# Gating the expert outputs as they leave PSUM, adding the shared expert to the residual early, and moving the down-projection evacuation from ScalarE to VectorE

A Trainium2 kernel in raw Bass, reviewed for correctness before it was run.

## The reference

~~~python
import math
import jax, jax.numpy as jnp
from jax import lax
import numpy as np
D_MODEL = 1024
BATCH = 1
SEQ = 256
DEPTH = 1
CHUNK = 64
D_MIX = D_MODEL
D_CONV = D_MIX // 2
CONV_K = 3
D_SSM = D_MIX - D_CONV
SSM_HEADDIM = 64
SSM_HEADS = D_SSM // SSM_HEADDIM
SSM_GROUPS = 2
SSM_STATE = 128
SSM_CONV_K = 4
D_XBC = D_SSM + 2 * SSM_GROUPS * SSM_STATE
D_IN_PROJ = 3 * D_CONV + D_SSM + D_XBC + SSM_HEADS
N_EXPERTS = 64
TOP_K = 8
N_EXPERT_GROUPS = 8
TOPK_GROUPS = 4
D_EXPERT = 256
D_SHARED = 256
ROUTED_SCALE = 2.5
EPS = 1e-6
kernel_name = "hybrid_conv_ssd_moe_adaln_block"
def rms_norm(x, g):
    xf = x.astype(jnp.float32)
    y = xf * lax.rsqrt(jnp.mean(xf * xf, axis=-1, keepdims=True) + EPS)
    return (y * g.astype(jnp.float32)).astype(x.dtype)
def modulate(h, shift, scale):
    return h * (1 + scale[:, None, :]) + shift[:, None, :]
def causal_dwconv(u, w):
    k, ch = w.shape
    return lax.conv_general_dilated(
        u, w[:, None, :].astype(u.dtype), window_strides=(1,), padding=[(k - 1, 0)],
        dimension_numbers=("NWC", "WIO", "NWC"), feature_group_count=ch)
def segsum(a):
    cs = jnp.cumsum(a, axis=-1)
    n = a.shape[-1]
    diff = cs[..., :, None] - cs[..., None, :]
    return jnp.where(jnp.tril(jnp.ones((n, n), dtype=bool)), diff, -jnp.inf)
def ssd_chunked(xh, dt, A, Bm, Cm):
    b, s, h, p = xh.shape
    g, n = Bm.shape[-2:]
    r = h // g
    nc = s // CHUNK
    x = xh.reshape(b, nc, CHUNK, g, r, p)
    dtc = dt.reshape(b, nc, CHUNK, g, r)
    Bc = Bm.reshape(b, nc, CHUNK, g, n)
    Cc = Cm.reshape(b, nc, CHUNK, g, n)
    a = jnp.moveaxis(dtc * A.reshape(g, r), 2, -1)
    a_cs = jnp.cumsum(a, axis=-1)
    dtx = x * dtc[..., None]
    cb = jnp.einsum("bclgn,bcsgn->bcgls", Cc, Bc)
    wts = cb[:, :, :, None] * jnp.exp(segsum(a))
    y_diag = jnp.einsum("bcgrls,bcsgrp->bclgrp", wts, dtx)
    decay_l = jnp.moveaxis(jnp.exp(a_cs[..., -1:] - a_cs), -1, 2)
    states = jnp.einsum("bclgn,bclgrp->bcgrpn", Bc, dtx * decay_l[..., None])
    chunk_decay = jnp.exp(a_cs[..., -1])
    def step(prev, inp):
        st, dec = inp
        return prev * dec[..., None, None] + st, prev
    init = jnp.zeros((b, g, r, p, n), jnp.float32)
    _, prev_states = lax.scan(step, init, (jnp.moveaxis(states, 1, 0), jnp.moveaxis(chunk_decay, 1, 0)))
    prev_states = jnp.moveaxis(prev_states, 0, 1)
    out_decay = jnp.moveaxis(jnp.exp(a_cs), -1, 2)
    y_off = jnp.einsum("bclgn,bcgrpn->bclgrp", Cc, prev_states) * out_decay[..., None]
    return (y_diag + y_off).reshape(b, s, h, p)
def short_conv_mixer(gate_b, gate_c, u, w):
    return gate_b * causal_dwconv(gate_c * u, w)
def ssd_mixer(z, xbc, dt_raw, conv_w, conv_b, dt_bias, a_log, d_skip, norm_g):
    b, s, _ = z.shape
    xbc = jax.nn.silu(causal_dwconv(xbc, conv_w) + conv_b.astype(xbc.dtype))
    gn = SSM_GROUPS * SSM_STATE
    xs, Bm, Cm = jnp.split(xbc.astype(jnp.float32), [D_SSM, D_SSM + gn], axis=-1)
    dt = jax.nn.softplus(dt_raw.astype(jnp.float32) + dt_bias.astype(jnp.float32))
    A = -jnp.exp(a_log.astype(jnp.float32))
    xh = xs.reshape(b, s, SSM_HEADS, SSM_HEADDIM)
    y = ssd_chunked(xh, dt, A, Bm.reshape(b, s, SSM_GROUPS, SSM_STATE), Cm.reshape(b, s, SSM_GROUPS, SSM_STATE))
    y = y + d_skip.astype(jnp.float32)[:, None] * xh
    y = y.reshape(b, s, D_SSM) * jax.nn.silu(z.astype(jnp.float32))
    return rms_norm(y, norm_g).astype(z.dtype)
def moe_ffn(h, w_router, router_bias, we_gate, we_up, we_down, ws_gate, ws_up, ws_down):
    b, s, d = h.shape
    t = h.reshape(b * s, d)
    scores = jax.nn.sigmoid(jnp.dot(t.astype(jnp.float32), w_router.astype(jnp.float32)))
    sel = scores + router_bias.astype(jnp.float32)
    grp = sel.reshape(-1, N_EXPERT_GROUPS, N_EXPERTS // N_EXPERT_GROUPS)
    grp_score = jnp.sum(lax.top_k(grp, 2)[0], axis=-1)
    _, grp_idx = lax.top_k(grp_score, TOPK_GROUPS)
    grp_mask = jnp.any(grp_idx[..., None] == jnp.arange(N_EXPERT_GROUPS), axis=-2)
    exp_mask = jnp.repeat(grp_mask, N_EXPERTS // N_EXPERT_GROUPS, axis=-1)
    _, idx = lax.top_k(jnp.where(exp_mask, sel, -jnp.inf), TOP_K)
    w = jnp.take_along_axis(scores, idx, axis=-1)
    w = w / jnp.sum(w, axis=-1, keepdims=True) * ROUTED_SCALE
    gates = jnp.sum(jax.nn.one_hot(idx, N_EXPERTS, dtype=jnp.float32) * w[..., None], axis=1).astype(t.dtype)
    out = (jax.nn.silu(t @ ws_gate) * (t @ ws_up)) @ ws_down
    for e in range(N_EXPERTS):
        hid = jax.nn.silu(t @ we_gate[e]) * (t @ we_up[e])
        out = out + gates[:, e:e + 1] * (hid @ we_down[e])
    return out.reshape(b, s, d)
def setup_inputs(seed: int = 0) -> dict:
    key = jax.random.key(seed)
    ks = iter(jax.random.split(key, 32))
    L = DEPTH
    def nrm(shape, scale):
        return jax.random.normal(next(ks), shape, jnp.float32) * scale
    x = nrm((BATCH, SEQ, D_MODEL), 1.0)
    c = nrm((BATCH, D_MODEL), 1.0)
    w_ada = nrm((L, D_MODEL, 6 * D_MODEL), 0.5 * D_MODEL ** -0.5)
    b_ada = nrm((L, 6 * D_MODEL), 0.02)
    norm_mix_g = 1.0 + nrm((L, D_MODEL), 0.02)
    w_in = nrm((L, D_MODEL, D_IN_PROJ), D_MODEL ** -0.5)
    conv_a_w = nrm((L, CONV_K, D_CONV), CONV_K ** -0.5)
    ssm_conv_w = nrm((L, SSM_CONV_K, D_XBC), SSM_CONV_K ** -0.5)
    ssm_conv_b = nrm((L, D_XBC), 0.02)
    dt0 = jnp.exp(jax.random.uniform(next(ks), (L, SSM_HEADS), jnp.float32, math.log(1e-3), math.log(1e-1)))
    ssm_dt_bias = dt0 + jnp.log(-jnp.expm1(-dt0))
    ssm_a_log = jnp.log(jax.random.uniform(next(ks), (L, SSM_HEADS), jnp.float32, 1.0, 16.0))
    ssm_d = 1.0 + nrm((L, SSM_HEADS), 0.1)
    ssm_norm_g = 1.0 + nrm((L, D_SSM), 0.02)
    w_out = nrm((L, D_MIX, D_MODEL), D_MIX ** -0.5)
    norm_ffn_g = 1.0 + nrm((L, D_MODEL), 0.02)
    w_router = nrm((L, D_MODEL, N_EXPERTS), D_MODEL ** -0.5)
    router_bias = nrm((L, N_EXPERTS), 0.01)
    we_gate = nrm((L, N_EXPERTS, D_MODEL, D_EXPERT), D_MODEL ** -0.5)
    we_up = nrm((L, N_EXPERTS, D_MODEL, D_EXPERT), D_MODEL ** -0.5)
    we_down = nrm((L, N_EXPERTS, D_EXPERT, D_MODEL), D_EXPERT ** -0.5)
    ws_gate = nrm((L, D_MODEL, D_SHARED), D_MODEL ** -0.5)
    ws_up = nrm((L, D_MODEL, D_SHARED), D_MODEL ** -0.5)
    ws_down = nrm((L, D_SHARED, D_MODEL), D_SHARED ** -0.5)
    norm_final_g = 1.0 + nrm((D_MODEL,), 0.02)
    return {"x": x, "c": c, "w_ada": w_ada, "b_ada": b_ada, "norm_mix_g": norm_mix_g,
            "w_in": w_in, "conv_a_w": conv_a_w, "ssm_conv_w": ssm_conv_w, "ssm_conv_b": ssm_conv_b,
            "ssm_dt_bias": ssm_dt_bias, "ssm_a_log": ssm_a_log, "ssm_d": ssm_d, "ssm_norm_g": ssm_norm_g,
            "w_out": w_out, "norm_ffn_g": norm_ffn_g, "w_router": w_router, "router_bias": router_bias,
            "we_gate": we_gate, "we_up": we_up, "we_down": we_down,
            "ws_gate": ws_gate, "ws_up": ws_up, "ws_down": ws_down, "norm_final_g": norm_final_g}
def reference(x, c, w_ada, b_ada, norm_mix_g, w_in, conv_a_w, ssm_conv_w, ssm_conv_b,
              ssm_dt_bias, ssm_a_log, ssm_d, ssm_norm_g, w_out, norm_ffn_g, w_router, router_bias,
              we_gate, we_up, we_down, ws_gate, ws_up, ws_down, norm_final_g):
    gn = SSM_GROUPS * SSM_STATE
    cuts = [D_CONV, 2 * D_CONV, 3 * D_CONV, 3 * D_CONV + D_SSM, 3 * D_CONV + D_SSM + D_XBC]
    for l in range(DEPTH):
        mod = (jnp.dot(c.astype(jnp.float32), w_ada[l].astype(jnp.float32)) + b_ada[l].astype(jnp.float32)).astype(x.dtype)
        sh1, sc1, g1, sh2, sc2, g2 = jnp.split(mod, 6, axis=-1)
        h = modulate(rms_norm(x, norm_mix_g[l]), sh1, sc1)
        proj = h @ w_in[l]
        cb, cc, cu, z, xbc, dt_raw = jnp.split(proj, cuts, axis=-1)
        y_a = short_conv_mixer(cb, cc, cu, conv_a_w[l])
        y_b = ssd_mixer(z, xbc, dt_raw, ssm_conv_w[l], ssm_conv_b[l], ssm_dt_bias[l],
                        ssm_a_log[l], ssm_d[l], ssm_norm_g[l])
        x = x + g1[:, None, :] * (jnp.concatenate([y_a, y_b], axis=-1) @ w_out[l])
        h = modulate(rms_norm(x, norm_ffn_g[l]), sh2, sc2)
        x = x + g2[:, None, :] * moe_ffn(h, w_router[l], router_bias[l], we_gate[l], we_up[l], we_down[l],
                                         ws_gate[l], ws_up[l], ws_down[l])
    return rms_norm(x, norm_final_g)
_drawn_inputs = setup_inputs
def setup_inputs(seed=0):
    import zlib
    import numpy as np
    out = dict(_drawn_inputs(seed))
    spreads = {}
    factors = {}
    for name, (base, spread) in spreads.items():
        noise = np.random.default_rng([zlib.crc32(name.encode()), seed]).standard_normal(out[name].shape)
        drawn = base * np.exp(spread * noise) if base else spread * noise
        out[name] = __import__('jax').numpy.asarray(drawn.astype(out[name].dtype))
    for name, factor in factors.items():
        out[name] = (out[name] * factor).astype(out[name].dtype)
    return out
~~~

## The kernel before

This version passed the check below.

Parts that the change does not touch are left out, as marked.

~~~python
from contextlib import ExitStack
import concourse.bass as bass
from concourse import mybir
P = 128
F32 = mybir.dt.float32
BF16 = mybir.dt.bfloat16
U32 = mybir.dt.uint32
ALU = mybir.AluOpType
ACT = mybir.ActivationFunctionType
AX = mybir.AxisListType
D = 1024
KD = D // P
TT = 2
TOK = TT * P
DC = 512
DS = 512
NH = 8
HD = 64
NG = 2
HPG = NH // NG
CBLK = DC // P
XB = (DS + 2 * NG * P) // P
CK = 3
SK = 4
EPS = 1e-6
NE = 64
TOPK = 8
NGR = 8
TOPG = 4
FE = 256
FT = FE // P
ROUTED_SCALE = 2.5
NSLOT = 5
PIECE = 768
LASTP = 776
SLOTW = KD * LASTP
GU = 2 * KD * FE
FIXED = 2
WIDE, MIXED, NARROW, PAIR = "wide", "mixed", "narrow", "pair"
UNITS = [[PAIR, NARROW, MIXED],
# ... lines 41 to 54 left out
KIND = [kind for unit in UNITS for kind in unit]
NPOS = len(KIND)
UNIT_OF = [i for i, unit in enumerate(UNITS) for _ in unit]
FIRST_POS = [UNIT_OF.index(i) for i in range(len(UNITS))]
ROWS = {WIDE: [128], MIXED: [96, 32], NARROW: [64], PAIR: [32, 32]}
EXPERTS = []
# ... lines 61 to 64 left out
PROC = [q for qs in EXPERTS for q in qs]
POS_OF = [p for q in range(NE) for p in range(NPOS) if q in EXPERTS[p]]
SLOT, USE = [2, 0, 1, 4, 3], [1] * NSLOT
# ... lines 68 to 70 left out
ROWS_OF = [ROWS[KIND[p]][EXPERTS[p].index(q)] for q, p in enumerate(POS_OF)]
N_ROWS = {rows: ROWS_OF[FIXED:].count(rows) for rows in (128, 96, 64, 32)}
N_OVER = {rows: sum(n for more, n in N_ROWS.items() if more > rows) for rows in N_ROWS}
RANK = [N_OVER[ROWS_OF[q]] + ROWS_OF[FIXED:q].count(ROWS_OF[q]) for q in range(FIXED, NE)]
MAXE = max(len([q for p in range(NPOS) if UNIT_OF[p] == i for q in EXPERTS[p]]) for i in range(len(UNITS)))
NCOL = 4
SLOT_COL = 256
PICK_COL = 320
BIG = 100000.0
R_CA, R_CS, R_CB, R_NG, R_NM = 0, CK * CBLK, CK * CBLK + SK * XB, CK * CBLK + SK * XB + XB, 56
R_BA = R_NM + KD
R_END = R_BA + 2 * KD
A, I, O, S = "ada", "in", "out", "shared"
LOADS = [(A, 0, 0), (A, 1, 1), (A, 2, 2), (I, 3, 3), (I, 2, 0), (A, 3, 1), (A, 4, 2), (I, 1, 1), (A, 5, 2),
         (I, 0, 3), (A, 6, 2), (O, 0, 0), (O, 1, 1), (A, 7, 2), (S, 0, 3), (A, 8, 2)]
ADA_COLS = 2 * D
ADA_K = [(0, 3), (3, 6), (6, 8)]
OUT_K = [(0, 6), (6, 8)]
OUT_ORDER = [4, 5, 6, 7, 2, 3, 0, 1]
ORDER = [21, 22, 23, 18, 19, 20, 16, 17, 12, 13, 14, 15, 8, 9, 10, 11, 6, 7, 4, 5, 2, 3, 0, 1]
CONVS = [5, 6, 7, 2, 3, 4, 0, 1]
LATE = 384
NQ = len(ORDER)
QB = 5
# ... lines 95 to 100 left out
def build(nc, x, c, w_ada, b_ada, norm_mix_g, w_in, conv_a_w, ssm_conv_w, ssm_conv_b, ssm_dt_bias,
          ssm_a_log, ssm_d, ssm_norm_g, w_out, norm_ffn_g, w_router, router_bias, we_gate, we_up,
          we_down, ws_gate, ws_up, ws_down, norm_final_g, out):
    with ExitStack() as ctx:
        def sb(name, shape, dt=F32):
            return ctx.enter_context(nc.sbuf_tensor(name, shape, dt))
        def sem(name):
            return ctx.enter_context(nc.semaphore(name))
        ring = sb("ring", [P, NSLOT - 1, SLOTW])
        X = sb("X", [P, TT, D])
        hT_at = nc.sbuf_base
        hT = sb("hT", [P, KD, TOK])
        MOD = sb("MOD", [P, 6 * D])
# ... lines 114 to 126 left out
        WR = sb("WR", [P, KD, NE])
        slotsp = WR[:, 0:4, :].rearrange("p (s k) n -> p s (k n)", s=2)
        slotsm = WR[:, 4:8, :].rearrange("p (s k) n -> p s (k n)", s=2)
        COL = sb("COL", [P, R_END])
# ... lines 131 to 141 left out
        RT = sb("RT", [P, TT, NE, NCOL], BF16)
# ... lines 143 to 158 left out
        PS = ctx.enter_context(nc.psum_tensor("PS", [P, 8, 512], F32))
        o = [0]
        def part(n):
            o[0] += n
            return arena[:, o[0] - n:o[0]]
        XPf = part(XB * 260)
        XP = XPf.rearrange("p (b n) -> p b n", b=XB)
        CU = XPf[:, 0:CBLK * TOK].rearrange("p (b n) -> p b n", b=CBLK)
        CB = XPf[:, CBLK * TOK:2 * CBLK * TOK].rearrange("p (b n) -> p b n", b=CBLK)
        XC = part(XB * TOK).rearrange("p (b n) -> p b n", b=XB)
        SZ = part(CBLK * TOK).rearrange("p (b n) -> p b n", b=CBLK)
        CC = part(CBLK * 258).rearrange("p (b n) -> p b n", b=CBLK)
        DTX = part(TT * DS).rearrange("p (t n) -> p t n", t=TT)
        prm = DTX[0:R_END, 0, 0:P]
        Ef = part(3 * NH * P)
        E = Ef.rearrange("p (h v n) -> p v h n", v=3, h=NH)
        YC = part(KD * TOK).rearrange("p (b n) -> p b n", b=KD)
        CBT = part(3 * NG * P).rearrange("p (v g n) -> p v g n", v=3, g=NG)
        XN = YC.rearrange("p b n -> p (b n)").rearrange("p (t n) -> p t n", t=TT)
        T1 = Ef[:, 0:2 * D].rearrange("p (t n) -> p t n", t=TT)
        SQ = Ef[:, 0:CBLK * TOK].rearrange("p (b n) -> p b n", b=CBLK)
        RSB = Ef[:, CBLK * TOK:CBLK * TOK + 2 * TOK].rearrange("p (b n) -> p b n", b=2)
        AB = MOD[:, 0:TT * NH * P].rearrange("p (t h n) -> p t h n", t=TT, h=NH)
        mod1 = Ef[:, 0:512]
        dtrow = Ef[:, 1024:1024 + TOK]
        o[0] = 0
        o[0] = 2 * TT * D
        SG = part(2 * FE).rearrange("p (b n) -> p b n", b=2)
        HID = part(2 * FE).rearrange("p (b n) -> p b n", b=2)
        HTT = part(2 * FE).rearrange("p (b n) -> p b n", b=2)
        y_at = arena_at + 4 * o[0]
        o[0] += 2 * D
        XTf = part(2 * KD * 256)
        XT = XTf.rearrange("p (b k n) -> p b k n", b=2, k=KD)
        scratch_at = o[0]
        H2P = arena[:, 0:2 * D].rearrange("p (t n) -> p t n", t=TT)
        SH = XTf[:, 0:TT * D].rearrange("p (t n) -> p t n", t=TT)
        Y = nc.alloc_sbuf_tensor_at("Y", [P, D], F32, offset=y_at)
        G = nc.alloc_sbuf_tensor_at("G", [P, 2, TT, 256], F32, offset=gffn_at)
        mod4_at = hT_at + 4 * (KD * TOK + 4 * D)
        SCAT = nc.alloc_sbuf_tensor_at("SCAT", [P, 2, TOK], F32, offset=mod4_at)
        onehot = nc.alloc_sbuf_tensor_at("onehot", [P, TT, MAXE, P], BF16, offset=arena_at + 4 * scratch_at)
        ring4 = nc.alloc_sbuf_tensor_at("ring4", [P, GU + FT * D], F32, offset=hT_at)
        o[0] = scratch_at
        W64 = TT * NE
        score = part(W64).rearrange("p (t e) -> p t e", t=TT)
        sel = part(W64).rearrange("p (t e) -> p t e", t=TT)
        msel = part(W64).rearrange("p (t e) -> p t e", t=TT)
        maskf = part(W64).rearrange("p (t e) -> p t e", t=TT)
        gates = part(W64).rearrange("p (t e) -> p t e", t=TT)
        top8 = part(TT * NGR * 8).rearrange("p (t g j) -> p t g j", t=TT, g=NGR)
# ... lines 210 to 293 left out
        shT_ready = sem("shT_ready")
        sy_ps = sem("sy_ps")
        sh_ready = sem("sh_ready")
        cur_copied = sem("cur_copied")
# ... lines 298 to 305 left out
        order_ps = sem("order_ps")
        order_ready = sem("order_ready")
        xT_ps = sem("xT_ps")
        xT_act = sem("xT_act")
        xT_dve = sem("xT_dve")
        gu_done = sem("gu_done")
        sg_ready = sem("sg_ready")
        hid_ready = sem("hid_ready")
        hidT_ps = sem("hidT_ps")
        hidT_ready = sem("hidT_ready")
        down_ps = sem("down_ps")
        y_ready = sem("y_ready")
        scat_ready = sem("scat_ready")
        summed = sem("summed")
        more_cap = sem("more_cap")
        more_cap_ps = sem("more_cap_ps")
        more_loaded = sem("more_loaded")
        more_onehot = sem("more_onehot")
        more_slot_ps = sem("more_slot_ps")
        more_slot = sem("more_slot")
        more_xT_ps = sem("more_xT_ps")
        more_xT = sem("more_xT")
        more_gu = sem("more_gu")
        more_sg = sem("more_sg")
        more_hid = sem("more_hid")
        more_hidT_ps = sem("more_hidT_ps")
        more_hidT = sem("more_hidT")
        more_down_ps = sem("more_down_ps")
        more_y = sem("more_y")
        more_scat = sem("more_scat")
        more_done = sem("more_done")
        fin_ss = sem("fin_ss")
        fin_ms = sem("fin_ms")
        fin_std = sem("fin_std")
# ... lines 340 to 344 left out
        block = ctx.enter_context(nc.Block())
        def bank(b):
            return PS[:, b, :]
        def ada_w(n):
# ... lines 349 to 358 left out
        def gu_cols(w, k, c=None):
            cols = w[:, :, k, :].rearrange("p a (n c) -> p a c n", c=FT)
            return cols if c is None else cols[:, :, c, :]
        def parts_before(p):
            return sum(2 if kind in (WIDE, MIXED) else 1 for kind in KIND[:p])
        def unit_cols(i):
# ... lines 365 to 385 left out
        def of_unit(i):
            return [q for p in range(FIRST_POS[i], FIRST_POS[i] + len(UNITS[i])) for q in EXPERTS[p]]
        def halves(p):
            return 2 if KIND[p] in (WIDE, MIXED) else 1
        def y_part(y, p, h):
            c0 = 512 * (halves(p) - 1 - h)
            return y[:, c0:c0 + 512]
        @block.sync
        def _(sp):
# ... lines 395 to 443 left out
            for q in range(FIXED, NE):
# ... lines 445 to 456 left out
                if before is not None:
                    if q - 1 >= NSLOT:
                        sp.wait_ge(down_ps, parts_before(POS_OF[PROC[q - 1 - NSLOT]] + 1))
                    elif SLOT[q - 1] == slot_of(load_no(S, 0)):
                        sp.wait_ge(sy_ps, TT)
                    load_down(SLOT[q - 1], we_down[0, before], down_loaded[SLOT[q - 1]])
                before = e
            sp.wait_ge(down_ps, parts_before(POS_OF[PROC[NE - 1 - NSLOT]] + 1))
            load_down(SLOT[NE - 1], we_down[0, before], down_loaded[SLOT[NE - 1]])
            sp.wait_ge(order_ready, 2)
# ... lines 467 to 480 left out
        def _(pool):
# ... lines 482 to 487 left out
            pool.affine_select(out=ident[:], in_=ident[:], compare_op=ALU.not_equal, fill=1.0, base=0,
                               pattern=[[-1, P]], channel_multiplier=1).then_inc(ident_ready, 1)
            pool.memset(MOD[:, 2 * D:6 * D], 0.0).then_inc(mod_zero, 1)
            link(pool.memset(ones[:], 1.0))
            link(pool.affine_select(out=tri[:], in_=ones[:], compare_op=ALU.is_ge, fill=0.0, base=0,
# ... lines 493 to 550 left out
        def _(act):
# ... lines 552 to 566 left out
            for t in range(TT):
                act.activation(XN[:, t, :], X[:, t, :], ACT.Square, accum_out=small[:, t:t + 1]).then_inc(ss_ready, 1)
            act.wait_ge(ms_ready, 1)
            act.activation(small[:, 4:6], small[:, 2:4], ACT.Sqrt).then_inc(std_ready, 1)
            act.wait_ge(rstd_ready, 1)
            act.wait_ge(ss_ready, TT)
            for t in range(TT):
                act.activation(XN[:, t, :], X[:, t, :], ACT.Copy, scale=small[:, 6 + t:7 + t]).then_inc(xn_ready, 1)
            act.dma_start(hrow[:, 0, :], ssm_dt_bias[0].partition_broadcast(P)).then_inc(hrow_in, 16)
            act.dma_start(hrow[:, 1, :], ssm_a_log[0].partition_broadcast(P)).then_inc(hrow_in, 16)
            act.wait_ge(prm_ps, 1)
            act.copy(COL[:], PS[:, 7, 0:R_END]).then_inc(col_ready, 1)
            act.wait_ge(xnT_ps, 1)
            for b in range(4):
                act.copy(hT[:, 2 * b:2 * b + 2, :].rearrange("p k n -> p (k n)"), bank(2 + b)).then_inc(xnT_ready, 1)
            act.wait_ge(mod_zero, 1)
            act.dma_start(MOD[0:1, 2 * D:6 * D], b_ada[0:1, 2 * D:6 * D]).then_inc(bada_in, 16)
            act.wait_ge(ab1_ready, 1)
            act.wait_ge(xnT_ready, 4)
# ... lines 586 to 609 left out
            for q, m in enumerate(ORDER):
# ... lines 611 to 614 left out
                if m >= 16:
                    act.copy(XP[:, m - 16, SK - 1:SK - 1 + TOK], src).then_inc(proj_evac, 1)
                elif m >= 12:
                    act.activation(SZ[:, m - 12, :], src, ACT.Silu).then_inc(proj_evac, 1)
                elif m >= 8:
                    act.copy(CU[:, m - 8, :], src).then_inc(proj_evac, 1)
                elif m >= 4:
                    act.copy(CC[:, m - 4, CK - 1:CK - 1 + TOK], src).then_inc(proj_evac, 1)
                else:
                    act.copy(CB[:, m, :], src).then_inc(proj_evac, 1)
                if q == 11:
                    for b in CONVS:
# ... lines 627 to 631 left out
                if q == 22:
                    act.wait_ge(yms_ready, 1)
                    act.activation(RSB[:, 0, :], RSB[:, 0, :], ACT.Sqrt).then_inc(ystd_ready, 1)
            def copy_mod_rows(rows):
                for r in rows:
                    act.wait_ge(modrow_ps, r + 1)
                    act.copy(MOD[:, 2 * D + 512 * r:2 * D + 512 * r + 512],
                             bank(r % 2)).then_inc(modrow_ready, 1)
            copy_mod_rows(range(6))
            def shared_silu(t):
                act.wait_ge(sgu_ps, t + 1)
                act.activation(SG[:, t, :], PS[:, 6 - 2 * t, 0:FE], ACT.Silu).then_inc(ssg_ready, 1)
            for t in range(TT):
                act.wait_ge(x2_ready, 2 * t + 2)
                act.activation(DTX[:, 0:2, :].rearrange("p t n -> p (t n)"), X[:, t, :], ACT.Square,
                               accum_out=small[:, t:t + 1]).then_inc(ss_ready, 1)
                act.wait_ge(ms_ready, t + 2)
                act.activation(small[:, 4 + t:5 + t], small[:, 2 + t:3 + t], ACT.Sqrt).then_inc(std_ready, 1)
                if t == 1:
                    copy_mod_rows(range(6, 8))
                act.wait_ge(h2_ready, t + 1)
                act.wait_ge(h2T_ps, t + 1)
                act.copy(hT[:, 0:4, t * P:(t + 1) * P], PS[:, 2 + 2 * t, :].rearrange("p (k n) -> p k n", k=4))
                act.copy(hT[:, 4:8, t * P:(t + 1) * P],
                         PS[:, 3 + 2 * t, :].rearrange("p (k n) -> p k n", k=4)).then_inc(h2T_ready, 1)
            act.wait_ge(logit_ps, TT)
# ... lines 658 to 660 left out
            def shared_hT(t):
                act.wait_ge(shT_ps, t + 1)
                act.copy(HTT[:, t, :], PS[:, 5, 0:FE]).then_inc(shT_ready, 1)
            shared_hT(0)
            shared_silu(1)
            shared_hT(1)
            def copy_xT(i, pairs):
                for j in pairs:
                    if j % 2 == 0:
                        _, w = unit_cols(i)
                        act.wait_ge(xT_ps, 4 * i + j + 1)
                        act.copy(XT[:, i % 2, 2 * j:2 * j + 2, 0:w],
                                 bank(xt_bank(4 * i + j)).rearrange("p (k n) -> p k n", k=2)[:, :, 0:w]).then_inc(xT_act, 1)
            def silu_gate(p):
                w = FE // 2 * halves(p)
                act.wait_ge(gu_done, p + 1)
                if p:
                    act.wait_ge(hid_ready, p)
                act.activation(SG[:, p % 2, 0:w], PS[:, 6, 0:w], ACT.Silu).then_inc(sg_ready, 1)
            def copy_hidT(p):
                w = FE // 2 * halves(p)
                act.wait_ge(hidT_ps, p + 1)
                act.copy(HTT[:, p % 2, 0:w], PS[:, 7, 0:w]).then_inc(hidT_ready, 1)
            def y_copy(p, h):
                act.wait_ge(down_ps, parts_before(p) + h + 1)
                act.copy(y_part(Y, p, h), bank(5)).then_inc(y_ready, 1)
            copy_xT(0, range(4))
            silu_gate(0)
            copy_hidT(0)
            for p in range(NPOS):
                if p + 1 < NPOS:
                    silu_gate(p + 1)
                else:
                    act.activation(small[:, 15:16], ident[:, 0:1], ACT.Sqrt)
                for pairs in gather_steps(p):
                    copy_xT(UNIT_OF[p] + 1, pairs)
                y_copy(p, 0)
                if p + 1 < NPOS:
                    copy_hidT(p + 1)
                if halves(p) == 2:
                    y_copy(p, 1)
            over = act.value_load(oflag[0:1, 0:1], min_val=0, max_val=1)
            with act.If(over > 0):
                for r in range(2):
                    with act.Fori(0, NE) as e:
                        for half in range(2):
                            act.wait_ge(more_xT_ps, e * 2 + (2 * NE * r + half + 1))
                            act.copy(XTf[:, 512 * half:512 * half + 512], bank(4)).then_inc(more_xT, 1)
                        act.wait_ge(more_gu, e + (NE * r + 1))
                        act.activation(SG[:, 0, :], PS[:, 6, 0:FE], ACT.Silu).then_inc(more_sg, 1)
                        act.wait_ge(more_hidT_ps, e + (NE * r + 1))
                        act.copy(HTT[:, 0, :], PS[:, 7, 0:FE]).then_inc(more_hidT, 1)
                        for half in range(2):
                            act.wait_ge(more_down_ps, e * 2 + (2 * NE * r + half + 1))
                            act.copy(Y[:, 512 * half:512 * half + 512], bank(5)).then_inc(more_y, 1)
            with act.Else():
                act.nop()
            for t in range(TT):
                act.wait_ge(fin_ss, t + 1)
                act.activation(SH[:, t, :], X[:, t, :], ACT.Square, accum_out=small[:, t:t + 1]).then_inc(ss_ready, 1)
                act.wait_ge(fin_ms, t + 1)
                act.activation(small[:, 4 + t:5 + t], small[:, 2 + t:3 + t], ACT.Sqrt).then_inc(fin_std, 1)
        @block.vector
        def _(dve):
            counts = {}
            def signal(ins, s):
                ins.then_inc(s, 1)
                counts[id(s)] = counts.get(id(s), 0) + 1
                return counts[id(s)]
            def link(ins, s=None):
                s = dve_step if s is None else s
                dve.wait_ge(s, signal(ins, s))
            def ada(j):
# ... lines 734 to 736 left out
                dve.wait_ge(loaded[slot_of(n)], loaded_count(n))
                dst = MOD[:, ADA_COLS * (j // 3):ADA_COLS * (j // 3) + ADA_COLS]
                for k in range(k0, k1):
                    ins = dve.scalar_tensor_tensor(out=dst, in0=w[:, k - k0, :], scalar=ccol[:, k:k + 1], in1=dst,
                                                   op0=ALU.mult, op1=ALU.add)
                    link(ins, ada_acc if k == k1 - 1 else None)
            dve.wait_ge(ss_ready, TT)
            link(dve.tensor_scalar(small[:, 2:4], small[:, 0:2], 1.0 / D, EPS, ALU.mult, ALU.add), ms_ready)
            dve.wait_ge(std_ready, 1)
            link(dve.reciprocal(small[:, 6:8], small[:, 4:6]), rstd_ready)
            dve.wait_ge(ada_used, 3)
            dve.tensor_copy(mod1, bank(1)).then_inc(mod1_ready, 1)
            dve.wait_ge(modcol_ps, 1)
            dve.wait_ge(col_ready, 1)
# ... lines 751 to 759 left out
            dve.wait_ge(consts, 1)
            link(dve.tensor_reduce(lastcols[:], ident[:].rearrange("p (g n) -> p n g", g=4)[:, 32 - NH:32, :], AX.X,
                                   ALU.add))
            dve.wait_ge(dtrow_ps, 1)
# ... lines 764 to 886 left out
            ada(8)
            dve.wait_ge(modrow_ready, 2)
            for t in range(TT):
                for h in range(2):
# ... lines 891 to 896 left out
                if t == 0:
                    dve.wait_ge(gains_in, 16 * 3)
                    dve.wait_ge(modrow_ready, 6)
                    link(dve.scalar_tensor_tensor(out=MOD[:, 4 * D:5 * D], in0=MOD[:, 4 * D:5 * D], scalar=1.0, in1=gffn[:],
                                                  op0=ALU.add, op1=ALU.mult))
# ... lines 902 to 958 left out
            def decode(i):
# ... lines 960 to 962 left out
                ps = PS[:, 7, SLOT_COL:SLOT_COL + n * NCOL].rearrange("p (e c) -> p e c", e=n)
                dve.tensor_scalar(tokf[:, cols], ps[:, :, 0], float(TOK), None, ALU.add).then_inc(slot_ready, 1)
                dve.tensor_reduce(gate[:, cols], ps[:, :, 1:4], AX.X, ALU.add).then_inc(slot_ready, 1)
            def sort_experts():
                ncol, kcol, rank, more, cap = (keycol[0:NE, i:i + 1] for i in range(5))
# ... lines 968 to 996 left out
            def copy_xT(i, pairs):
                for j in pairs:
                    if j % 2 == 1:
                        _, w = unit_cols(i)
                        dve.wait_ge(xT_ps, 4 * i + j + 1)
                        dve.tensor_copy(XT[:, i % 2, 2 * j:2 * j + 2, 0:w],
                                        bank(xt_bank(4 * i + j)).rearrange("p (k n) -> p k n", k=2)[:, :, 0:w]
                                        ).then_inc(xT_dve, 1)
            def hidden(p):
                w = FE // 2 * halves(p)
                dve.wait_ge(sg_ready, p + 1)
                dve.scalar_tensor_tensor(out=HID[:, p % 2, 0:w], in0=SG[:, p % 2, 0:w], scalar=gate[:, p:p + 1],
                                         in1=PS[:, 6, w:2 * w], op0=ALU.mult, op1=ALU.mult).then_inc(hid_ready, 1)
            def scatter_matrix(p):
                if p >= 2:
                    dve.wait_ge(summed, p - 1)
                dve.tensor_scalar(SCAT[:, p % 2, :], tokrow, tokf[:, p:p + 1], None,
                                  ALU.is_equal).then_inc(scat_ready, 1)
            sort_experts()
            shared_hidden(1)
            gather_matrix(0)
            overflow_flag()
            link(dve.tensor_tensor(gates, score, maskf, ALU.mult))
            link(dve.tensor_reduce(grank[:, :, 0:1], gates, AX.X, ALU.add))
            link(dve.reciprocal(grank[:, :, 0:1], grank[:, :, 0:1]))
            for t in range(TT):
                link(dve.tensor_scalar(gates[:, t, :], gates[:, t, :], grank[:, t, 0:1], ROUTED_SCALE,
                                       ALU.mult, ALU.mult))
            for part_no in range(3):
                rt = RT[:, :, :, 1 + part_no]
                link(dve.tensor_copy(rt, gates), rt_ready)
# ... lines 1028 to 1037 left out
            for p in range(NPOS):
                i, place = UNIT_OF[p], p - FIRST_POS[UNIT_OF[p]]
                if place == 0:
                    dve.wait_ge(slot_ready, 2 * (i + 1))
                if p + 1 < NPOS:
                    if UNIT_OF[p + 1] > i:
                        dve.wait_ge(slot_ready, 2 * (i + 2))
                    hidden(p + 1)
                if place == 0 and i + 1 < len(UNITS):
                    decode(i + 1)
                for part_no, pairs in enumerate(gather_steps(p)):
                    copy_xT(i + 1, pairs)
                    if part_no == 0:
                        scatter_matrix(p)
                if place == 1 and i + 2 < len(UNITS):
                    gather_matrix(i + 2)
                    one_hots(i + 2)
            over = dve.value_load(oflag[0:1, 0:1], min_val=0, max_val=1)
            with dve.If(over > 0):
                dve.wait_ge(summed, NPOS)
                dve.tensor_copy(capb[0:NE, :], keycol[0:NE, 4:5].to_broadcast([NE, P])).then_inc(more_cap, 1)
                dve.wait_ge(more_cap_ps, 1)
                for t in range(TT):
                    dve.tensor_tensor(rankm[:, t, :], rankm[:, t, :], PS[:, 7, 0:NE], ALU.subtract).then_inc(more_cap, 1)
                dve.wait_ge(more_cap, 1 + TT)
                dve.memset(small[:, 13:14], 0.0).then_inc(more_done, 1)
                for r in range(2):
                    if r:
                        dve.tensor_scalar(rankm[:], rankm[:], float(-P), None, ALU.add).then_inc(more_cap, 1)
                        dve.wait_ge(more_cap, 2 + TT)
                    with dve.Fori(0, NE) as e:
# ... lines 1069 to 1072 left out
                                              ALU.is_equal).then_inc(more_onehot, 1)
                        dve.tensor_copy(rtcur[:, :, 0:1, :], RT[:, :, bass.ds(e, 1), :]).then_inc(more_onehot, 1)
                        dve.wait_ge(more_slot_ps, e + (NE * r + 1))
                        dve.tensor_scalar(tokf[:, 0:1], PS[:, 7, 0:1], float(TOK), None, ALU.add).then_inc(more_slot, 1)
                        dve.tensor_reduce(gate[:, 0:1], PS[:, 7, 1:4], AX.X, ALU.add).then_inc(more_slot, 1)
                        dve.wait_ge(more_slot, e * 2 + (2 * NE * r + 2))
                        dve.tensor_scalar(SCAT[:, 0, :], tokrow, tokf[:, 0:1], None,
                                          ALU.is_equal).then_inc(more_scat, 1)
                        dve.wait_ge(more_sg, e + (NE * r + 1))
                        dve.scalar_tensor_tensor(out=HID[:, 0, :], in0=SG[:, 0, :], scalar=gate[:, 0:1],
                                                 in1=PS[:, 6, FE:2 * FE], op0=ALU.mult,
                                                 op1=ALU.mult).then_inc(more_hid, 1)
                        dve.wait_ge(more_done, e + (NE * r + 2))
            with dve.Else():
                dve.nop()
            dve.wait_ge(summed, NPOS)
            dve.wait_ge(modrow_ready, 8)
            for t in range(TT):
                link(dve.tensor_tensor(SH[:, t, :].rearrange("p (a n) -> p a n", a=2), PS[:, 2 * t:2 * t + 2, :],
                                       MOD[:, 5 * D:6 * D].rearrange("p (a n) -> p a n", a=2), ALU.mult))
                link(dve.tensor_tensor(X[:, t, :], X[:, t, :], SH[:, t, :], ALU.add), fin_ss)
            for t in range(TT):
                dve.wait_ge(ss_ready, 2 * TT + t + 1)
                link(dve.tensor_scalar(small[:, 2 + t:3 + t], small[:, t:t + 1], 1.0 / D, EPS, ALU.mult, ALU.add),
                     fin_ms)
                dve.wait_ge(fin_std, t + 1)
                link(dve.reciprocal(small[:, 8 + t:9 + t], small[:, 4 + t:5 + t]))
                link(dve.scalar_tensor_tensor(out=X[:, t, :], in0=X[:, t, :], scalar=small[:, 8 + t:9 + t],
                                              in1=gfin[:], op0=ALU.mult, op1=ALU.mult), out_ready)
        @block.tensor
        def _(pe):
            pe.wait_ge(ident_ready, 1)
            pe.wait_ge(params_in, 16 * 6)
            pe.transpose(PS[:, 7, 0:R_END], prm, ident[0:R_END, 0:R_END]).then_inc(prm_ps, 1)
            def ada_rows(part_no):
                n = load_no(A, part_no)
# ... lines 1109 to 1119 left out
            for k in range(KD):
                for t in range(TT):
                    m = pe.transpose(PS[:, 2 + k // 2, (k % 2) * TOK + t * P:(k % 2) * TOK + t * P + P],
                                     XN[:, t, k * P:(k + 1) * P], ident[:])
            m.then_inc(xnT_ps, 1)
            ada_rows(2)
            pe.wait_ge(mod1_ready, 1)
            for q in range(4):
                m = pe.matmul(PS[:, 0, q:2 * KD:4], mod1[:, q * P:(q + 1) * P], ident[:, 0:P:32], start=True, stop=True)
            m.then_inc(modcol_ps, 1)
            n3 = load_no(I, 3)
# ... lines 1131 to 1221 left out
            def mod_rows(r):
                c0 = 2 * D + 512 * r
                pe.wait_ge(ada_acc, 3 * (r // 4 + 1))
                if r >= 2:
                    pe.wait_ge(modrow_ready, r - 1)
                pe.matmul(bank(r % 2), ones[:], MOD[:, c0:c0 + 512], start=True, stop=True).then_inc(modrow_ps, 1)
            pe.wait_ge(y_used, CBLK)
            for r in range(4):
# ... lines 1230 to 1277 left out
            def shared_down(t):
                pe.wait_ge(shT_ready, t + 1)
                w = down_w(slot_of(ns))
                for h in range(2):
                    for cc in range(FT):
                        m = pe.matmul(bank(2 * t + h), HTT[:, t, cc * P:(cc + 1) * P], w[:, cc, 512 * h:512 * h + 512],
                                      start=(cc == 0), stop=(cc == FT - 1))
                m.then_inc(sy_ps, 1)
            def slot_values(i):
                pe.wait_ge(onehot_ready, 2 * sum(len(of_unit(j)) for j in range(i + 1)))
# ... lines 1288 to 1345 left out
            def hidden_transposes(p):
                pe.wait_ge(hid_ready, p + 1)
                for cc in range(halves(p)):
                    m = pe.transpose(PS[:, 7, cc * P:(cc + 1) * P], HID[:, p % 2, cc * P:(cc + 1) * P], ident[:])
                m.then_inc(hidT_ps, 1)
            def down(p, half):
                if half == 0:
                    pe.wait_ge(hidT_ready, p + 1)
                    for q in EXPERTS[p]:
                        pe.wait_ge(down_loaded[SLOT[q]], 16 * USE[q])
                pe.wait_ge(y_ready, parts_before(p) + half)
                w = [down_w(SLOT[q]) for q in EXPERTS[p]]
                for cc in range(FT):
                    if KIND[p] == WIDE:
                        m = pe.matmul(bank(5), HTT[:, p % 2, cc * P:(cc + 1) * P],
                                      w[0][:, cc, 512 * half:512 * half + 512], start=(cc == 0), stop=(cc == FT - 1))
                    elif KIND[p] == MIXED:
                        for r0, r1, u in ((0, 32, 0), (32, 64, 0), (64, 96, 0), (96, 128, 1)):
                            m = pe.matmul(PS[r0:r1, 5, :], HTT[:, p % 2, cc * P + r0:cc * P + r1],
                                          w[u][:, cc, 512 * half:512 * half + 512], start=(cc == 0),
                                          stop=(cc == FT - 1))
                    elif KIND[p] == NARROW:
                        for c in range(2):
                            m = pe.matmul(PS[64 * c:64 * c + 64, 5, :], HTT[:, p % 2, 64 * cc:64 * cc + 64],
                                          w[0][:, cc, 512 * c:512 * c + 512], start=(cc == 0), stop=(cc == FT - 1))
                    else:
                        for g in range(4):
                            c, sub = g // 2, g % 2
                            m = pe.matmul(PS[32 * g:32 * g + 32, 5, :],
                                          HTT[:, p % 2, 64 * cc + 32 * sub:64 * cc + 32 * sub + 32],
                                          w[sub][:, cc, 512 * c:512 * c + 512], start=(cc == 0), stop=(cc == FT - 1))
                m.then_inc(down_ps, 1)
            def add_up(p):
                pe.wait_ge(y_ready, parts_before(p + 1))
                pe.wait_ge(scat_ready, p + 1)
                for t in range(TT):
                    for c in range(2):
                        if halves(p) == 2:
                            m = pe.matmul(bank(2 * t + c), SCAT[:, p % 2, t * P:(t + 1) * P], y_part(Y, p, c),
                                          start=False, stop=True, skip_group_check=True)
                        else:
                            m = pe.matmul(bank(2 * t + c), SCAT[64 * c:64 * c + 64, p % 2, t * P:(t + 1) * P],
                                          Y[64 * c:64 * c + 64, 0:512], start=False, stop=True,
                                          skip_group_check=True)
                m.then_inc(summed, 1)
            h2_transposes(0)
            for r in range(6, 8):
                mod_rows(r)
            pe.wait_ge(gains_in, 16 * 3)
            logits(0)
            pe.wait_ge(loaded[slot_of(ns)], loaded_count(ns))
            shared_gate_up(0, range(0, 1))
            h2_transposes(1)
            shared_gate_up(0, range(1, 2))
            logits(1)
# ... lines 1401 to 1404 left out
            pe.matmul(PS[:, 7, 0:NE], trib[:], maskb[:, 0, :], start=True, stop=True)
            pe.matmul(PS[:, 7, NE:2 * NE], trib[:], maskb[:, 1, :], start=True, stop=False)
            pe.matmul(PS[:, 7, NE:2 * NE], onesb[:], maskb[:, 0, :], start=False, stop=True)
            pe.matmul(PS[:, 7, 2 * NE:3 * NE], onesb[:], maskb[:, 0, :], start=True, stop=False)
            pe.matmul(PS[:, 7, 2 * NE:3 * NE], onesb[:], maskb[:, 1, :], start=False, stop=True)
            pe.matmul(PS[0:NE, 7, 3 * NE:3 * NE + 2], maskb[:, 0, :], onesb[:, 0:2], start=True, stop=False)
            pe.matmul(PS[0:NE, 7, 3 * NE:3 * NE + 2], maskb[:, 1, :], onesb[:, 0:2], start=False,
                      stop=True).then_inc(rank_ps, 1)
            shared_gate_up(1, range(1, 2))
# ... lines 1414 to 1417 left out
            shared_hidden_transposes(0)
            pe.wait_ge(modrow_ready, 8)
            shared_down(0)
            shared_hidden_transposes(1)
# ... lines 1422 to 1460 left out
            with pe.If(over > 0):
                pe.wait_ge(more_cap, 1)
                pe.matmul(PS[:, 7, 0:NE], capb[0:NE, :], ident[0:NE, 0:NE], start=True, stop=True).then_inc(more_cap_ps, 1)
                for r in range(2):
                    with pe.Fori(0, NE) as e:
# ... lines 1466 to 1490 left out
                        for half in range(2):
                            if half:
                                pe.wait_ge(more_y, e * 2 + (2 * NE * r + 1))
                            for cc in range(FT):
                                m = pe.matmul(bank(5), HTT[:, 0, cc * P:(cc + 1) * P],
                                              down_w(0)[:, cc, 512 * half:512 * half + 512], start=(cc == 0),
                                              stop=(cc == FT - 1))
                            m.then_inc(more_down_ps, 1)
                        pe.wait_ge(more_y, e * 2 + (2 * NE * r + 2))
                        pe.wait_ge(more_scat, e + (NE * r + 1))
                        for t in range(TT):
# ... lines 1502 to 1508 left out
_INS = ["x", "c", "w_ada", "b_ada", "norm_mix_g", "w_in", "conv_a_w", "ssm_conv_w", "ssm_conv_b", "ssm_dt_bias",
        "ssm_a_log", "ssm_d", "ssm_norm_g", "w_out", "norm_ffn_g", "w_router", "router_bias", "we_gate", "we_up",
        "we_down", "ws_gate", "ws_up", "ws_down", "norm_final_g"]
_OUTS = [((1, 256, 1024), "float32")]
def kernel(**inputs):
# ... lines 1514 to 1519 left out
    for name in _INS:
        a = _np.ascontiguousarray(inputs[name])
        arrays[f"in_{name}_dram"] = a
        args.append(nc.dram_tensor(f"in_{name}_dram", a.shape, _mybir.dt.from_np(a.dtype), kind="ExternalInput").ap())
    for i, (shape, dtype) in enumerate(_OUTS):
        dt = _mybir.dt.from_np(_np.dtype(dtype))
        args.append(nc.dram_tensor(f"out_{i}_dram", shape, dt, kind="ExternalOutput").ap())
# ... lines 1527 to 1530 left out
~~~

## The change

The MoE tail used to keep shared and routed sums together in PSUM banks 0 to 3, then multiply by the AdaLN gate and add the residual once every expert was done. This version multiplies each expert output by the gate while VectorE copies it out of bank 5, so the sum in banks 0 to 3 arrives already gated. The shared expert's gated output is added to `X` at position 0, and the routed accumulation then starts afresh in the same banks. The final step becomes one add of PSUM to `X`, and ScalarE loses the Y copies.

~~~diff
--- before.py
+++ after.py
@@ -191,10 +191,12 @@
         XTf = part(2 * KD * 256)
         XT = XTf.rearrange("p (b k n) -> p b k n", b=2, k=KD)
         scratch_at = o[0]
         H2P = arena[:, 0:2 * D].rearrange("p (t n) -> p t n", t=TT)
+        GS = arena[:, 2 * D:4 * D].rearrange("p (t n) -> p t n", t=TT)
         SH = XTf[:, 0:TT * D].rearrange("p (t n) -> p t n", t=TT)
         Y = nc.alloc_sbuf_tensor_at("Y", [P, D], F32, offset=y_at)
+        gpair = nc.alloc_sbuf_tensor_at("gpair", [P, 512], F32, offset=y_at + 4 * D)
         G = nc.alloc_sbuf_tensor_at("G", [P, 2, TT, 256], F32, offset=gffn_at)
         mod4_at = hT_at + 4 * (KD * TOK + 4 * D)
         SCAT = nc.alloc_sbuf_tensor_at("SCAT", [P, 2, TOK], F32, offset=mod4_at)
         onehot = nc.alloc_sbuf_tensor_at("onehot", [P, TT, MAXE, P], BF16, offset=arena_at + 4 * scratch_at)
@@ -314,8 +316,10 @@
         hidT_ps = sem("hidT_ps")
         hidT_ready = sem("hidT_ready")
         down_ps = sem("down_ps")
         y_ready = sem("y_ready")
+        gpair_ready = sem("gpair_ready")
+        shared_added = sem("shared_added")
         scat_ready = sem("scat_ready")
         summed = sem("summed")
         more_cap = sem("more_cap")
         more_cap_ps = sem("more_cap_ps")
@@ -680,26 +684,18 @@
             def copy_hidT(p):
                 w = FE // 2 * halves(p)
                 act.wait_ge(hidT_ps, p + 1)
                 act.copy(HTT[:, p % 2, 0:w], PS[:, 7, 0:w]).then_inc(hidT_ready, 1)
-            def y_copy(p, h):
-                act.wait_ge(down_ps, parts_before(p) + h + 1)
-                act.copy(y_part(Y, p, h), bank(5)).then_inc(y_ready, 1)
             copy_xT(0, range(4))
             silu_gate(0)
             copy_hidT(0)
             for p in range(NPOS):
                 if p + 1 < NPOS:
                     silu_gate(p + 1)
-                else:
-                    act.activation(small[:, 15:16], ident[:, 0:1], ACT.Sqrt)
                 for pairs in gather_steps(p):
                     copy_xT(UNIT_OF[p] + 1, pairs)
-                y_copy(p, 0)
                 if p + 1 < NPOS:
                     copy_hidT(p + 1)
-                if halves(p) == 2:
-                    y_copy(p, 1)
             over = act.value_load(oflag[0:1, 0:1], min_val=0, max_val=1)
             with act.If(over > 0):
                 for r in range(2):
                     with act.Fori(0, NE) as e:
@@ -709,13 +705,11 @@
                         act.wait_ge(more_gu, e + (NE * r + 1))
                         act.activation(SG[:, 0, :], PS[:, 6, 0:FE], ACT.Silu).then_inc(more_sg, 1)
                         act.wait_ge(more_hidT_ps, e + (NE * r + 1))
                         act.copy(HTT[:, 0, :], PS[:, 7, 0:FE]).then_inc(more_hidT, 1)
-                        for half in range(2):
-                            act.wait_ge(more_down_ps, e * 2 + (2 * NE * r + half + 1))
-                            act.copy(Y[:, 512 * half:512 * half + 512], bank(5)).then_inc(more_y, 1)
             with act.Else():
                 act.nop()
+            act.activation(small[:, 15:16], ident[:, 0:1], ACT.Sqrt)
             for t in range(TT):
                 act.wait_ge(fin_ss, t + 1)
                 act.activation(SH[:, t, :], X[:, t, :], ACT.Square, accum_out=small[:, t:t + 1]).then_inc(ss_ready, 1)
                 act.wait_ge(fin_ms, t + 1)
@@ -1011,8 +1005,18 @@
                 if p >= 2:
                     dve.wait_ge(summed, p - 1)
                 dve.tensor_scalar(SCAT[:, p % 2, :], tokrow, tokf[:, p:p + 1], None,
                                   ALU.is_equal).then_inc(scat_ready, 1)
+            def gated(p, h):
+                g = MOD[:, 5 * D + 512 * h:5 * D + 512 * h + 512] if halves(p) == 2 else gpair[:]
+                dve.wait_ge(down_ps, parts_before(p) + h + 1)
+                dve.tensor_tensor(y_part(Y, p, h), bank(5), g, ALU.mult).then_inc(y_ready, 1)
+            def add_shared():
+                dve.wait_ge(sy_ps, TT)
+                for t in range(TT):
+                    link(dve.tensor_tensor(GS[:, t, :].rearrange("p (a n) -> p a n", a=2), PS[:, 2 * t:2 * t + 2, :],
+                                           MOD[:, 5 * D:6 * D].rearrange("p (a n) -> p a n", a=2), ALU.mult))
+                    link(dve.tensor_tensor(X[:, t, :], X[:, t, :], GS[:, t, :], ALU.add), shared_added)
             sort_experts()
             shared_hidden(1)
             gather_matrix(0)
             overflow_flag()
@@ -1048,11 +1052,19 @@
                 for part_no, pairs in enumerate(gather_steps(p)):
                     copy_xT(i + 1, pairs)
                     if part_no == 0:
                         scatter_matrix(p)
+                if p == 0:
+                    dve.wait_ge(modrow_ready, 8)
+                    dve.tensor_copy(gpair[0:64, :], MOD[0:64, 5 * D:5 * D + 512]).then_inc(gpair_ready, 1)
+                    dve.tensor_copy(gpair[64:128, :], MOD[64:128, 5 * D + 512:6 * D]).then_inc(gpair_ready, 1)
+                    dve.wait_ge(gpair_ready, 2)
+                    add_shared()
                 if place == 1 and i + 2 < len(UNITS):
                     gather_matrix(i + 2)
                     one_hots(i + 2)
+                for h in range(halves(p)):
+                    gated(p, h)
             over = dve.value_load(oflag[0:1, 0:1], min_val=0, max_val=1)
             with dve.If(over > 0):
                 dve.wait_ge(summed, NPOS)
                 dve.tensor_copy(capb[0:NE, :], keycol[0:NE, 4:5].to_broadcast([NE, P])).then_inc(more_cap, 1)
@@ -1081,17 +1093,20 @@
                         dve.wait_ge(more_sg, e + (NE * r + 1))
                         dve.scalar_tensor_tensor(out=HID[:, 0, :], in0=SG[:, 0, :], scalar=gate[:, 0:1],
                                                  in1=PS[:, 6, FE:2 * FE], op0=ALU.mult,
                                                  op1=ALU.mult).then_inc(more_hid, 1)
+                        for half in range(2):
+                            cols = slice(512 * half, 512 * half + 512)
+                            dve.wait_ge(more_down_ps, e * 2 + (2 * NE * r + half + 1))
+                            dve.tensor_tensor(Y[:, cols], bank(5), MOD[:, 5 * D + 512 * half:5 * D + 512 * half + 512],
+                                              ALU.mult).then_inc(more_y, 1)
                         dve.wait_ge(more_done, e + (NE * r + 2))
             with dve.Else():
                 dve.nop()
             dve.wait_ge(summed, NPOS)
-            dve.wait_ge(modrow_ready, 8)
             for t in range(TT):
-                link(dve.tensor_tensor(SH[:, t, :].rearrange("p (a n) -> p a n", a=2), PS[:, 2 * t:2 * t + 2, :],
-                                       MOD[:, 5 * D:6 * D].rearrange("p (a n) -> p a n", a=2), ALU.mult))
-                link(dve.tensor_tensor(X[:, t, :], X[:, t, :], SH[:, t, :], ALU.add), fin_ss)
+                link(dve.tensor_tensor(X[:, t, :].rearrange("p (a n) -> p a n", a=2), PS[:, 2 * t:2 * t + 2, :],
+                                       X[:, t, :].rearrange("p (a n) -> p a n", a=2), ALU.add), fin_ss)
             for t in range(TT):
                 dve.wait_ge(ss_ready, 2 * TT + t + 1)
                 link(dve.tensor_scalar(small[:, 2 + t:3 + t], small[:, t:t + 1], 1.0 / D, EPS, ALU.mult, ALU.add),
                      fin_ms)
@@ -1377,16 +1392,18 @@
                 m.then_inc(down_ps, 1)
             def add_up(p):
                 pe.wait_ge(y_ready, parts_before(p + 1))
                 pe.wait_ge(scat_ready, p + 1)
+                if p == 0:
+                    pe.wait_ge(shared_added, TT)
                 for t in range(TT):
                     for c in range(2):
                         if halves(p) == 2:
                             m = pe.matmul(bank(2 * t + c), SCAT[:, p % 2, t * P:(t + 1) * P], y_part(Y, p, c),
-                                          start=False, stop=True, skip_group_check=True)
+                                          start=(p == 0), stop=True, skip_group_check=True)
                         else:
                             m = pe.matmul(bank(2 * t + c), SCAT[64 * c:64 * c + 64, p % 2, t * P:(t + 1) * P],
-                                          Y[64 * c:64 * c + 64, 0:512], start=False, stop=True,
+                                          Y[64 * c:64 * c + 64, 0:512], start=(p == 0), stop=True,
                                           skip_group_check=True)
                 m.then_inc(summed, 1)
             h2_transposes(0)
             for r in range(6, 8):
~~~

## The check

The check is the build for the chip, then a run in the instruction-level simulator with its race detector on. The run must end, and the outputs must be finite and agree with the reference within bounds. The ways it can end:

A. it passes
B. a data race: two accesses to the same memory (SBUF, PSUM or DRAM) that nothing orders, a PSUM bank conflict among them
C. a semaphore race: a wait that different increments can meet, or an increment or clear that is not ordered with a wait and can change what the wait sees
D. deadlock or hang: instructions wait on each other for ever, whether the build finds the cycle, the simulator stops, or the run times out
E. NaN or inf turns up in an output or on the way
F. wrong values: finite, but they differ from the reference by more than the check allows
G. a read of memory that was never written or still holds another tile's data, or an access out of bounds
H. the build refuses the kernel: no space, an operand or instruction that the hardware rules do not allow, or a check of the builder such as low-precision accumulation
I. the chip stops the program with an error

## The review, before the run

**Banks 0 to 3.** PE writes them in `shared_down`; VectorE now reads them in `add_shared` after `dve.wait_ge(sy_ps, TT)`. `shared_down` raises `sy_ps` once per `t`, so 2 meets TT. PE overwrites only after `pe.wait_ge(shared_added, TT)`, and the two linked adds give exactly 2.

At `p == 0` the kind is PAIR, so each bank 2t+c gets one matmul with `start=True`. That clears the bank's written bits and overwrites, as the Trainium skill's PSUM page describes for `first_mm`. All later positions accumulate. The shared sum is then only in `X`, so it is neither lost nor counted twice.

**Gate columns.** `down(p, half)` computes output columns 512·half. `y_part` stores half 0 at 512 and half 1 at 0, and `add_up` reads through the same function. `gated` uses `5 * D + 512 * h`, which matches the output column rather than the storage column. For NARROW and PAIR, partitions 0–63 hold columns 0–511 and 64–127 hold 512–1023; `gpair` is built that way. The overflow path uses plain order for both `Y` and the gate.

**Bank 5 and Y.** `gated` waits for the same `down_ps` counts as the old ScalarE copy. `down` waits `y_ready` at `parts_before(p) + half`; each part still increments once, from one engine in order. Y write against an older `add_up` read rests on the same PE order as before.

**Lost ScalarE waits.** ScalarE no longer waits on `down_ps`, which used to protect HTT. `copy_hidT(p)` still waits for `hidden_transposes(p)`. The old ScalarE order places that in the PE stream after every `down(p-2, …)`, so in-order matmul completion covers the reuse of `HTT[:, p % 2]`. `y_ready` is also no longer raised by ScalarE itself. Bank 6 stays covered through `sg_ready` and `hid_ready`, and `down` waits `hidT_ready` itself. `slot_values(1)` shares bank 7 with the hidT copy at position 0, where no `y_ready` could have protected it, so an explicit wait very probably exists in the omitted lines.

**Deadlock.** VectorE reaches `gated(p, 0)` after `hidden(p+1)`, `decode`, `copy_xT` and `scatter_matrix(p)`. ScalarE formerly did `silu_gate(p+1)` and its even `copy_xT` before `y_copy(p, 0)`, so PE must already issue those gate/up matmuls and those gathers before it needs `y_ready`. The scatter's `summed >= p-1` needs only `add_up(p-2)`, whose Y parts come from earlier VectorE trips. A cycle would need an odd-only gather, or a `slot_values`, issued after `down(p, 1)`; the old ScalarE order makes that unlikely.

**Memory.** FFN arena offsets in floats: `H2P` 0–2047, `GS` 2048–4095, `SG` from 4096. Y is 5632–6655 and `gpair` 6656–7167, inside the 2·D reserved. `gpair` overlaps the old `DTX` scratch, whose ScalarE squares feed the second norm and so precede it. `GS` overlaps `XC`, whose readers feed the out projection. `MOD[:, 5D:6D]` is outside `ring4` (MOD 0–4D) and `SCAT` (4D to 4D+512). It is fully written once `modrow_ready` is 8, which is waited for before `gpair` is built.

**X.** `add_shared` writes it after the second norm's readers, because logits and routing depend on them. The final add reads it in place after a linked wait.

**ScalarE tail.** The square overwrites `SH`, which is XT storage. It waits for `fin_ss`, issued after `summed >= NPOS`, so PE has finished with XT. The Sqrt warm-up writes only column 15 of `small`.

**Overflow.** Per expert, `more_hid`, two `more_down_ps`/`more_y` pairs and `more_done` match PE's waits.

**Operands and numerics.** Each new `tensor_tensor` that reads PSUM has one PSUM input and one SBUF input. Everything is fp32, and gating before a one-hot scatter only reorders rounding.

**Least trust:** the omitted PE loop, meaning the order of gathers and `slot_values` against `down(p, 1)`, and any bank-7 ordering that came through ScalarE's `y_ready`.

A 0.79, B 0.07, C 0.02, D 0.05, E 0.01, F 0.03, G 0.01, H 0.02, I 0.00

Forecast: A.

## The result

The version passed the check. It also gave the right result on a Trainium2 chip.

## An earlier try

An earlier version of this change failed with a data race:

~~~text
RaceCondition: Single-core race (core 0)
WRITE(arena) without proper synchronization with prior op READ(arena) which is PE instruction #504, but this WRITE is only synchronized with PE instructions through #494.
Prior Instruction I-5752 :  PE Matmult wait:S[gu_loaded1]>=64 out=[dt.float32@PS_set+3072:[[4096, 32], [1, 512]]] in=[dt.float32@ring_set+12416:[[24832, 128], [2048, 2], [1, 2], [2, 128]], dt.float32@arena_set+7808:[[13352, 128], [1, 32]]] start_tensor_calc=True stop_tensor_calc=False tile_size=(128, 32) tile_position=(0, 0) 
Current Instruction I-4314 : DVE TensorTensor wait:S[sy_ps]>=2 out=[dt.float32@arena_set+7208:[[13352, 128], [1, 1024]]] in=[dt.float32@PS_set:[[4096, 128], [1, 1024]], dt.float32@MOD_set+5120:[[6144, 128], [1, 1024]]] op=AluOpType.mult  update:S[dve_step]++1
~~~

From that version to this one:

~~~diff
--- before.py
+++ after.py
@@ -186,18 +186,19 @@
         SG = part(2 * FE).rearrange("p (b n) -> p b n", b=2)
         HID = part(2 * FE).rearrange("p (b n) -> p b n", b=2)
         HTT = part(2 * FE).rearrange("p (b n) -> p b n", b=2)
         y_at = arena_at + 4 * o[0]
         o[0] += 2 * D
         XTf = part(2 * KD * 256)
         XT = XTf.rearrange("p (b k n) -> p b k n", b=2, k=KD)
         scratch_at = o[0]
         H2P = arena[:, 0:2 * D].rearrange("p (t n) -> p t n", t=TT)
+        GS = arena[:, 2 * D:4 * D].rearrange("p (t n) -> p t n", t=TT)
         SH = XTf[:, 0:TT * D].rearrange("p (t n) -> p t n", t=TT)
         Y = nc.alloc_sbuf_tensor_at("Y", [P, D], F32, offset=y_at)
         gpair = nc.alloc_sbuf_tensor_at("gpair", [P, 512], F32, offset=y_at + 4 * D)
         G = nc.alloc_sbuf_tensor_at("G", [P, 2, TT, 256], F32, offset=gffn_at)
         mod4_at = hT_at + 4 * (KD * TOK + 4 * D)
         SCAT = nc.alloc_sbuf_tensor_at("SCAT", [P, 2, TOK], F32, offset=mod4_at)
         onehot = nc.alloc_sbuf_tensor_at("onehot", [P, TT, MAXE, P], BF16, offset=arena_at + 4 * scratch_at)
         ring4 = nc.alloc_sbuf_tensor_at("ring4", [P, GU + FT * D], F32, offset=hT_at)
         o[0] = scratch_at
@@ -1006,21 +1007,21 @@
                 dve.tensor_scalar(SCAT[:, p % 2, :], tokrow, tokf[:, p:p + 1], None,
                                   ALU.is_equal).then_inc(scat_ready, 1)
             def gated(p, h):
                 g = MOD[:, 5 * D + 512 * h:5 * D + 512 * h + 512] if halves(p) == 2 else gpair[:]
                 dve.wait_ge(down_ps, parts_before(p) + h + 1)
                 dve.tensor_tensor(y_part(Y, p, h), bank(5), g, ALU.mult).then_inc(y_ready, 1)
             def add_shared():
                 dve.wait_ge(sy_ps, TT)
                 for t in range(TT):
-                    link(dve.tensor_tensor(T1[:, t, :].rearrange("p (a n) -> p a n", a=2), PS[:, 2 * t:2 * t + 2, :],
+                    link(dve.tensor_tensor(GS[:, t, :].rearrange("p (a n) -> p a n", a=2), PS[:, 2 * t:2 * t + 2, :],
                                            MOD[:, 5 * D:6 * D].rearrange("p (a n) -> p a n", a=2), ALU.mult))
-                    link(dve.tensor_tensor(X[:, t, :], X[:, t, :], T1[:, t, :], ALU.add), shared_added)
+                    link(dve.tensor_tensor(X[:, t, :], X[:, t, :], GS[:, t, :], ALU.add), shared_added)
             sort_experts()
             shared_hidden(1)
             gather_matrix(0)
             overflow_flag()
             link(dve.tensor_tensor(gates, score, maskf, ALU.mult))
             link(dve.tensor_reduce(grank[:, :, 0:1], gates, AX.X, ALU.add))
             link(dve.reciprocal(grank[:, :, 0:1], grank[:, :, 0:1]))
             for t in range(TT):
                 link(dve.tensor_scalar(gates[:, t, :], gates[:, t, :], grank[:, t, 0:1], ROUTED_SCALE,
~~~

## Which parts matter

Each of these was run through the same check:

- the change without its part at lines 1052 to 1055 (from `if place == 1 and i + 2 < len(UNITS):`) of the kernel before: deadlocked ("DeadlockException: Deadlock detected! / simulate(): machine quiescent with 17 timeline(s) still parked — deadlock: /   core 0 I-1767: parked on SemWait { wait: SyncWait { sync_type: semaphore, id: 196, ant_name: Some("slot_ps"), wait_mode: sem_ge_imm, wait_value: Some(3), wait_reg: None }, receive_overhead_ns: 8 }")
- the change without its part at lines 1381 to 1388 (from `for t in range(TT):`) of the kernel before: gave wrong values ("output 0 (1, 256, 1024): relative error 5.360e-01 (under 2e-2 is asked for); farthest at (0, 139, 292): -0.6496235728263855 for -3.6765313148498535")

## Why

**Where the shared product is staged.** The earlier try fixes this point. It wrote the product to `T1`, which is `Ef[:, 0:2 * D]`. Counting the `part` calls, `Ef` begins at float 7208 (2080 + 2048 + 1024 + 1032 + 1024), so `T1[:, 0, :]` covers 7208 to 8231. In the FFN layout `XTf` begins at 7680. The detector named a VectorE write at `arena_set+7208` and a PE read at `arena_set+7808`, which is buffer 0 of `XT`, k block 0, columns 128 to 159. At that point VectorE was ordered only behind PE #494, and the read was #504. The wait `dve.wait_ge(sy_ps, TT)` proves the shared down-projection finished; it says nothing of gate/up matmuls that come later and still read `XT`.

The passing version uses `GS = arena[:, 2 * D:4 * D]`, floats 2048 to 4095. `H2P` ends at 2047 and `SG` starts at 4096. A start 1 float later would already have touched `SG`. Between the two versions only this buffer changed.

**Banks 0 to 3.** `shared_down` fills them, and `sy_ps` reaches 2 before `add_shared` reads them. Position 0 is `PAIR`, so `add_up(0)` issues one matmul over the whole of each bank with `start=(p == 0)`. Later positions add to it. The shared term then lives only in `X`, already gated.

The run without lines 1381 to 1388 lost both the start flags and the `shared_added` wait, and it gave a relative error of 5.360e-01. With `start=False` the ungated shared sum stays in the banks, and the final add puts it on top of the gated one in `X`.

That run reported no race, and the code shows why the missing wait need not cause one. On VectorE `add_shared()` stands before `gated(0, 0)`, and each of its adds is followed by a wait through `link`. `add_up(0)` waits for `y_ready` at `parts_before(1)`, which is 1, and only `gated(0, 0)` can give that 1. So `y_ready` orders the overwrite by itself. Dropping the `shared_added` wait alone was not run.

**Bank 5 and `Y`.** The `gated` loop is the only source of `y_ready`. The run without lines 1052 to 1055 left it out together with the `if p == 0:` block before it (`gpair` and `add_shared`), and it deadlocked. In code order, PE passes `down(0, 0)`, which asks for 0. Its next `y_ready` wait, in `add_up(0)` or `down(1, 0)`, asks for 1 and is never met. The printed waiter wants `slot_ps` at 3; the likely holder is PE, stopped earlier in its own stream, but the line that raises `slot_ps` is left out. The run also lacked the `shared_added` increments, so it does not test the `gated` loop alone; by the code the missing `y_ready` is enough to stop PE, since `add_up(0)` asks for it before `shared_added`. It is the passing run that shows their new place on VectorE makes no cycle.

**Gate columns.** `y_part` stores half 0 at 512 and half 1 at 0, while `down(p, half)` computes output columns 512·half. `gated` uses `5 * D + 512 * h`, which follows the output columns. Taking the storage column would swap the halves of the gate (not run). `gpair` holds columns 0–511 on partitions 0–63 and 512–1023 on 64–127, as `NARROW` and `PAIR` lay them out.

**Not settled.** The results do not say whether `oflag` was set, so the overflow branch with its new `more_y` increments may not have run. The order of `down`, `add_up` and `slot_values` on PE is left out, so the protection of `Y` and `HTT` against reuse rests on the clean race report, not on a line that can be quoted.

## On a chip

The check counts a PSUM bank conflict as a race, so its pass speaks for the uses of banks 0 to 3 and 5 that ran in the simulator and not for a branch left untaken. Such order matters on a chip: the Trainium skill's PSUM page says the hardware does not arbitrate two engines on one bank and quadrant, but raises an error and can return wrong data. The reported Trainium2 run gave the right result, which speaks for that run alone; nothing shown tells whether the overflow branch was taken there.

## The review in hindsight

The forecast was right. Two steps decided it: "The shared sum is then only in `X`, so it is neither lost nor counted twice", which the wrong-values run confirms from the other side, and the float count that put `GS` at 2048–4095 with `SG` from 4096, which is the question on which the earlier try failed.

One addition and one small flaw remain. The review says "PE overwrites only after `pe.wait_ge(shared_added, TT)`", which is right. Besides that, `add_shared()` precedes `gated(0, 0)` on VectorE, so the `y_ready` wait in `add_up` already orders the overwrite, and the new semaphore is a second guard. And "`GS` overlaps `XC`" is incomplete: `XPf` runs to float 2079, so `GS` also covers its last 32 floats. Neither changes the conclusion.

## What to carry to other kernels

When a step moves earlier in a kernel, recount the byte range of its scratch buffer against what is live at the new time; a name from an earlier phase, like `T1` here, can lie over a buffer that another engine is reading. A wait that proves the step's input is ready does not prove its scratch is free. When a term moves out of a PSUM sum, check that the first matmul afterwards restarts the sum in every bank and quadrant that still holds the term, or the term is counted twice. When an evacuation moves to another engine, check that the new place supplies every increment that the old one did.
